# A change to a kernel

A Trainium2 kernel in Tile. Each change is traced through the code before it is run; then its result is given, and at the end why.

## The inputs

From the reference program:

~~~python
D_MODEL = 1024
BATCH = 1
SEQ = 128
DEPTH = 2
DEC_BATCH = 1
DEC_SEQ = 512
PAST_LEN = 128
GRID_W = 64
HEAD_DIM = 64
N_MOD = 6
EPS = 1e-6
ROPE_BASE = 10000.0
NEG = -1e30
MLA_HEADS = 12
Q_LORA = 384
KV_LORA = 256
QK_NOPE = 64
QK_ROPE = 32
V_DIM = 64
MLA_SCALE = (QK_NOPE + QK_ROPE) ** -0.5
MLA_QBLOCK = 128
POOL_WINDOWS = (2, 4, 8, 16)
POOL_GROUP = D_MODEL // 16
POOL_DIM = 4 * POOL_GROUP
NA_HEADS = 8
NA_KH_MAX = 8
NA_KW = 16
NA_QCB = 16
NA_KCB = 32
SWA_HEADS = 8
SWA_KV_HEADS = 2
SWA_GROUP = SWA_HEADS // SWA_KV_HEADS
SWA_WINDOW = 128
SWA_BLOCK = 128
D_FF = 2816
CONV_W = 3
EVEN_IN = Q_LORA + KV_LORA + QK_ROPE + POOL_DIM
ODD_IN = 3 * NA_HEADS * HEAD_DIM + (SWA_HEADS + 2 * SWA_KV_HEADS) * HEAD_DIM
MIX_WIDTH = MLA_HEADS * V_DIM + POOL_DIM
N_EVEN = (DEPTH + 1) // 2
N_ODD = DEPTH // 2
kernel_name = 'hybrid_diffusion_trunk_step'
~~~

The reference program's inputs, by name, type and shape:

~~~text
x_prompt: float32 [1, 128, 1024]
x_sample: float32 [1, 512, 1024]
cache_mla_latent: float32 [1, 1, 128, 288]
cache_na_kv: float32 [1, 1, 128, 2, 8, 64]
cache_swa_kv: float32 [1, 1, 128, 2, 2, 64]
c: float32 [1, 1024]
c_ctx: float32 [1024]
w_mod: float32 [2, 1024, 6144]
b_mod: float32 [2, 6144]
norm_mix: float32 [2, 1024]
norm_ffn: float32 [2, 1024]
norm_final: float32 [1024]
w_in_even: float32 [1, 1024, 928]
mla_q_norm: float32 [1, 384]
mla_kv_norm: float32 [1, 256]
w_uq: float32 [1, 384, 1152]
w_ukv: float32 [1, 256, 1536]
w_pool: float32 [1, 4, 64, 64]
pool_scale: float32 [1, 256]
w_out_even: float32 [1, 1024, 1024]
w_in_odd: float32 [1, 1024, 2304]
na_rpb: float32 [1, 8, 15, 31]
swa_sink: float32 [1, 8]
w_out_odd: float32 [1, 1024, 1024]
w_up: float32 [2, 1024, 5632]
conv_w: float32 [2, 3, 5632]
conv_b: float32 [2, 5632]
w_down: float32 [2, 2816, 1024]
~~~

## The kernel

This version passes the check below. Parts that the changes do not touch are left out, as marked.

~~~python
from collections import deque
from contextlib import ExitStack
import numpy as np
import concourse.bass as bass
from concourse import mybir
F32 = mybir.dt.float32
F32R = mybir.dt.float32r
AF = mybir.ActivationFunctionType
ALU = mybir.AluOpType
AX = mybir.AxisListType
PSUM = bass.MemoryType.PSUM
DRAM = bass.MemoryType.DRAM
P = 128
D = 1024
KT = 8
NS = 512
NP = 128
W = 642
PO = 513
EPS = 1e-6
DFF = 2816
NFF = 22
CHUNKS = ((0, 8), (8, 16), (16, 22))
MH = 12
NEG = -1e30
def Fv(ap):
    return ap.bitcast(F32)
HALF = ((0, 322), (322, 642))
PE = mybir.EngineType.PE
ENGINES = {PE, mybir.EngineType.Activation, mybir.EngineType.DVE, mybir.EngineType.Pool}
class Trunk:
    def __init__(self, tc, i, o):
        self.tc, self.nc, self.i, self.o = tc, tc.nc, i, o
        self.uid = 0
        self.jobs = deque()
        self.done = set()
        self.ready = deque()
        self.since = 0
    def T(self, pool, tag, shape, dt=F32, bufs=1):
        self.uid += 1
        return pool.tile(shape, dt, tag=tag, name=f"{tag}_{self.uid}", bufs=bufs)
    def pool(self, name, **kw):
        return self.tc.tile_pool(name=name, bufs=1, reuse_waits="tile", **kw)
    def PS(self, tag):
        banks, n = self.ptags[tag]
        return self.T(self.pt, tag, [P, 512 * banks], F32, n)
    def split(self, hi, lo, src, lo_engine=None):
        self.nc.scalar.copy(hi, src)
        (lo_engine or self.nc.vector).tensor_sub(lo, src, Fv(hi))
    def load_w(self, src, n, lo_engine=None):
        raw = self.T(self.wp, "raw", [P, n], F32, 3)
        self.nc.sync.dma_start(raw, src)
        hi = self.T(self.wp, "whi", [P, n], F32R, 3)
        lo = self.T(self.wp, "wlo", [P, n], F32R, 3)
        self.split(hi, lo, raw, lo_engine)
        return hi, lo
    def mm3(self, out, terms):
        for _ in self.mm3_steps(out, terms):
            pass
    def mm3_steps(self, out, terms):
        n, k = len(terms) * 3, 0
        for ah, al, bh, bl in terms:
            for l, r in ((ah, bh), (ah, bl), (al, bh)):
                self.pe = self.nc.tensor.matmul(out, lhsT=l, rhs=r, start=k == 0, stop=k == n - 1)
                k += 1
            yield 3 * max(out.shape[1], 256) / 2400
    def proj_steps(self, ps, w, rhs, half, stride=P, off=0, m=P, order=None):
        hi, lo = w
        c0, c1 = HALF[half]
        out = ps[:m, 512 - 322 + c0 : 512 - 322 + c1]
        terms = []
        for k in order or range(len(rhs[half])):
            rh, rl = rhs[half][k]
            a = slice(k * stride + off, k * stride + off + m)
            terms.append((hi[:, a], lo[:, a], rh, rl))
        yield from self.mm3_steps(out, terms)
    def proj_half(self, *a, **kw):
        for _ in self.proj_steps(*a, **kw):
            pass
    def proj(self, w, rhs, **kw):
        ps = self.PS("mm")
        for half in range(2):
            self.proj_half(ps, w, rhs, half, **kw)
        return ps[: kw.get("m", P), 190:832]
    def acts(self):
        return [[None] * KT, [None] * KT]
    def act(self, half):
        w = HALF[half][1] - HALF[half][0]
        return tuple(self.T(self.hp, "h" + "ab"[half], [P, w], F32R, 16) for _ in range(2))
    def add_job(self, key, gen):
        self.jobs.append((key, gen))
    def step(self):
        key, gen = self.jobs[0]
        try:
            return next(gen)
        except StopIteration:
            self.jobs.popleft()
            self.done.add(key)
            return 0.0
    def fill(self, us):
        while us > 0 and self.jobs:
            us -= self.step()
    def need(self, key):
        while key not in self.done:
            self.step()
    def after(self, a, b):
        self.tc.add_manual_dep(a.ins, b.ins.name, mybir.DependencyInfo(mybir.DependencyClass.NoSync, mybir.DependencyReason.DATA),
                               reason="issue order")
    def start(self, pool, h):
# ... lines 110 to 117 left out
        def products(m, k):
            raw = self.T(pool, "mraw", [P, D], F32, 8)
            nc.sync.dma_start(raw, i["w_mod"][0, k * P : (k + 1) * P, m * D : (m + 1) * D])
            for b in range(2):
                c = slice(b * 512, (b + 1) * 512)
                nc.tensor.matmul(rows[m][:2, c], lhsT=self.cs[:, k, :], rhs=raw[:, c], start=k == 0, stop=k == KT - 1)
        def take(m):
            row = self.T(pool, "mrow", [2, D], F32, 2)
            nc.scalar.copy(row[:, 0:512], rows[m][:2, 0:512])
            nc.scalar.copy(row[:, 512:D], rows[m][:2, 512:D])
            return row
        def column(m, row):
            col = self.PS("b")
            for k in range(KT):
                nc.tensor.matmul(col[:, 2 * k : 2 * k + 2], lhsT=row[:, k * P : (k + 1) * P], rhs=self.eye2, start=True, stop=True)
            self.mod_bias(0, m, slice(0, KT), col[:, 0:16].rearrange("p (k v) -> p k v", v=2))
        acc = [None, None]
        for k in range(KT):
            products(1, k)
            nc.sync.dma_start(x[k], i["xT"][:, k, :])
            for half in range(2):
                acc[half] = self.add_sq(pool, f"sq{half}", x[k][:, slice(*HALF[half])], acc[half])
        row = take(1)
        products(0, 0)
        rs = [None, None]
        for half, (a, b) in enumerate(HALF):
            rs[half] = self.rs(pool, acc[half], D, b - a)
            products(0, 1 + half)
            if not half:
                column(1, row)
        ts = [list(self.norm_scale(pool, x, rs[half], half, 0, 1, 16)) for half in range(2)]
        for k in range(3, KT):
            if k > 4:
                self.first_w.append(self.load_w(i["w_in_even"][(5, 6, 0)[k - 5]], D, nc.gpsimd))
            products(0, k)
        column(0, take(0))
        for half in range(2):
            self.norm_shift(h, ts[half], half, 0, 0)
    def mod_bias(self, l, m, ks, col):
        nc = self.nc
        n = ks.stop - ks.start
        b = self.bmod[:, l, m, ks].unsqueeze(2).to_broadcast([P, n, 2])
        dst = self.mod[l][:, m, ks]
        nc.vector.tensor_tensor(out=dst, in0=col, in1=b, op=ALU.add)
        if m in (1, 4):
            g = self.gains[:, 2 * l + (m == 4), ks].unsqueeze(2).to_broadcast([P, n, 2])
            nc.vector.scalar_tensor_tensor(out=dst, in0=dst, scalar=1.0, in1=g, op0=ALU.add, op1=ALU.mult)
    def mod_step(self, pool, l, m, u, k):
        nc = self.nc
        raw = self.T(pool, "mraw", [P, 512], F32, self.mraw)
        c0 = m * D + u * 512
        nc.sync.dma_start(raw, self.i["w_mod"][l, k * P : (k + 1) * P, c0 : c0 + 512])
        if k == 0:
            self.acc = [self.T(pool, f"acc{v}", [P, 512]) for v in range(2)]
        for v in range(2):
            acc, s = self.acc[v], self.cs[:, k, v : v + 1]
            if k == 0:
                nc.scalar.activation(acc, raw, AF.Copy, scale=s)
            elif v and not self.dve_mods:
                t = self.T(pool, "mt", [P, 512], F32, 2)
                nc.scalar.activation(t, raw, AF.Copy, scale=s)
                nc.gpsimd.tensor_add(acc, acc, t)
            else:
                nc.vector.scalar_tensor_tensor(out=acc, in0=raw, scalar=s, in1=acc, op0=ALU.mult, op1=ALU.add)
        if k < KT - 1:
            return
        red = self.T(self.cp, "mred", [P, 2, 16], F32, 3)
        for v in range(2):
            tr = self.T(pool, "mt", [P, 512], F32, 2)
            nc.vector.transpose(tr, self.acc[v])
            nc.vector.tensor_reduce(out=red[:, v, :], in_=tr.rearrange("p (c i) -> p c i", i=32), op=ALU.add, axis=AX.X)
        self.ready.append((l, m, u, red))
    def mod_finish(self, ps_tag):
        while self.ready:
            l, m, u, red = self.ready.popleft()
            col = self.PS(ps_tag)
            for q in range(4):
                mm = self.nc.tensor.matmul(col[:, 0:8], lhsT=self.sel[:, q, :], rhs=red[:, :, q::4], start=q == 0, stop=q == 3)
                self.after(mm, self.pe)
            self.mod_bias(l, m, slice(4 * u, 4 * u + 4), col[:, 0:8].rearrange("p (v k) -> p k v", v=2))
    def mods(self, pool, ps_tag, n):
        for _ in range(n):
            if self.todo:
                self.mod_step(pool, *self.todo.popleft())
            self.since = 0 if not self.ready else self.since + 1
            if self.since > 4:
                self.mod_finish(ps_tag)
    def rs(self, pool, acc, d, n, ps_tag="b"):
        nc = self.nc
        v = self.PS(ps_tag)[:, 0:n]
        nc.tensor.matmul(v, lhsT=self.ones, rhs=acc, start=True, stop=True)
        r = self.T(pool, "r", [P, 322], F32, 2)[:, :n]
        q = self.T(pool, "r2", [P, 322], F32, 1)[:, :n]
        pre = nc.scalar.preload_act_table_set("natural_log_exp_and_others")
        self.after(pre, self.squared)
        ln = nc.scalar.activation(r, v, AF.Ln, scale=1.0 / d, bias=self.eps)
        self.after(ln, pre)
        nc.scalar.activation(r, r, AF.Exp, scale=-0.5)
        nc.vector.tensor_mul(q, r, r)
        nc.vector.scalar_tensor_tensor(out=q, in0=v, scalar=EPS * d, in1=q, op0=ALU.add, op1=ALU.mult)
        nc.vector.tensor_scalar(out=q, in0=q, scalar1=-0.5 / d, scalar2=1.5, op0=ALU.mult, op1=ALU.add)
        nc.vector.tensor_mul(r, r, q)
        return r
    def add_sq(self, pool, tag, src, acc, engine=None):
        sq = self.T(pool, tag, [P, 322], F32, 2 if tag == "sqz" else 3)[:, : src.shape[1]]
        self.squared = self.nc.scalar.activation(sq, src, AF.Square)
        if acc is not None:
            (engine or self.nc.vector).tensor_add(sq, acc, sq)
        return sq
    def norm_half(self, pool, h, x, acc, half, l, ms, ma, bufs=2):
        rs = self.rs(pool, acc, D, HALF[half][1] - HALF[half][0])
        self.norm_shift(h, self.norm_scale(pool, x, rs, half, l, ma, bufs), half, l, ms)
    def parts(self, half):
        c0, c1 = HALF[half]
        for v, a, b in ((0, c0, min(c1, NS)), (1, max(c0, PO), min(c1, PO + NP))):
            if b > a:
                yield v, slice(a - c0, b - c0)
    def norm_scale(self, pool, x, rs, half, l, ma, bufs):
        c0, c1 = HALF[half]
        for k in range(KT):
            t = self.T(pool, "nt", [P, 322], F32, bufs)
            for v, c in self.parts(half):
                self.nc.vector.scalar_tensor_tensor(out=t[:, c], in0=x[k][:, c0:c1][:, c], scalar=self.mod[l][:, ma, k, v : v + 1],
                                                    in1=rs[:, c], op0=ALU.mult, op1=ALU.mult)
            yield t
    def norm_shift(self, h, ts, half, l, ms):
        nc = self.nc
        for k, t in enumerate(ts):
            hi, lo = self.act(half)
            if half:
                nc.gpsimd.memset(Fv(hi)[:, 190:320:129], 0.0)
                nc.gpsimd.memset(Fv(lo)[:, 190:320:129], 0.0)
            for v, c in self.parts(half):
                ss = self.mod[l][:, ms, k, v : v + 1]
                nc.scalar.activation(hi[:, c], t[:, c], AF.Identity, bias=ss)
                nc.vector.scalar_tensor_tensor(out=lo[:, c], in0=t[:, c], scalar=ss, in1=Fv(hi[:, c]), op0=ALU.add, op1=ALU.subtract)
            h[half][k] = (hi, lo)
    def add_x(self, l, m, j, xt, ps, a0, a1):
        nc = self.nc
        for v, a, b in ((0, a0, min(a1, NS)), (1, max(a0, PO), min(a1, PO + NP))):
            if b > a:
                nc.vector.scalar_tensor_tensor(out=xt[:, a:b], in0=ps[:, a:b], scalar=self.mod[l][:, m, j, v : v + 1],
                                               in1=xt[:, a:b], op0=ALU.mult, op1=ALU.add)
    def out_proj(self, pool, l, oT, xsrc, after):
        nc = self.nc
        x, w, h = [], [], self.acts()
        with self.pool(f"wout{l}") as wpool:
            for half in range(2):
                acc = None
                for j in range(KT):
                    if not half:
                        xt = self.T(pool, "x", [P, W], F32, 8)
                        nc.sync.dma_start(xt, xsrc[:, j, :])
                        x.append(xt)
                        raw = self.T(self.wp, "raw", [P, D], F32, 3)
                        nc.sync.dma_start(raw, self.i["w_out"][l, j])
                        if j < 3:
                            w.append([self.T(self.wp, t, [P, D], F32R, 3) for t in ("whi", "wlo")])
                        else:
                            w.append([self.T(wpool, "wo", [P, D], F32R, 10) for _ in range(2)])
                        self.split(*w[j], raw)
                    ps = self.PS("mm")
                    self.proj_half(ps, w[j], oT, half, order=(6, 7, 0, 1, 2, 3, 4, 5) if l == 0 else range(KT))
                    self.add_x(l, 2, j, x[j], ps[:, 190:832], *HALF[half])
                    acc = self.add_sq(pool, f"sq{half}", x[j][:, slice(*HALF[half])], acc)
                    after()
                self.mod_finish("b")
                self.norm_half(pool, h, x, acc, half, l, 3, 4)
        return x, h
    def lead(self, jobs, rhs, n):
        n = min(n, len(jobs))
        first = []
        for load, _ in jobs[:n]:
            ps, w = self.PS("mm"), load()
            self.proj_half(ps, w, rhs, 0)
            first.append((ps, w))
        for j, (load, evac) in enumerate(jobs):
            if j < n:
                ps, w = first[j]
                self.proj_half(ps, w, rhs, 1)
                evac(ps[:, 190:832])
            else:
                evac(self.proj(load(), rhs))
    def ffn(self, pool, l, h, x, after, tail):
        with self.pool(f"ffn_in{l}") as pi:
            self.ffn_body(pool, pi, l, h, x, after, tail)
    def ffn_body(self, pool, pi, l, h, x, after, tail):
        nc = self.nc
        cw, cb = self.convw[:, l], self.convb[:, l]
        g, half_done = {}, {}
        def evac(f, side, ps):
            j = side * NFF + f
            u = self.T(pi, "u", [P, W], F32, 4)
            nc.scalar.activation(u, ps, AF.Identity, scale=cw[:, j, 1:2], bias=cb[:, j : j + 1])
            nc.vector.scalar_tensor_tensor(out=u[:, 1:W], in0=ps[:, 0 : W - 1], scalar=cw[:, j, 0:1], in1=u[:, 1:W],
                                           op0=ALU.mult, op1=ALU.add)
            nc.vector.scalar_tensor_tensor(out=u[:, 0 : W - 1], in0=ps[:, 1:W], scalar=cw[:, j, 2:3], in1=u[:, 0 : W - 1],
                                           op0=ALU.mult, op1=ALU.add)
            if side == 0:
                half_done[f] = u
                return
            a = half_done.pop(f)
            nc.scalar.activation(u, u, AF.Silu)
            nc.vector.tensor_mul(a, a, u)
            hi = self.T(pi, "g", [P, W], F32R, 18)
            lo = self.T(pi, "g", [P, W], F32R, 18)
            self.split(hi, lo, a)
            g[f] = (hi, lo)
            after()
        def up(f, side):
            return (lambda: self.load_w(self.i["w_up"][l, f, side], D), lambda ps: evac(f, side, ps))
        for f0, f1 in CHUNKS:
            jobs = [up(f, side) for f in range(f0, f1) for side in range(2)]
            self.lead(jobs, h, 3 if f0 == 0 else 0)
            rhs = [[tuple(t[:, slice(*HALF[half])] for t in g[f]) for f in range(f0, f1)] for half in range(2)]
            load = lambda j: self.load_w(self.i["w_down"][l, j, :, f0 * P : f1 * P], (f1 - f0) * P)
            if f1 < NFF:
                for j in range(KT):
                    ps = self.proj(load(j), rhs)
                    self.add_x(l, 5, j, x[j], ps, 0, W)
                continue
            for half in range(2):
                acc = None
                for j in range(KT):
                    ps = self.PS("mm")
                    self.proj_half(ps, load(j), rhs, half)
                    self.add_x(l, 5, j, x[j], ps[:, 190:832], *HALF[half])
                    acc = self.add_sq(pool, f"sq{half}", x[j][:, slice(*HALF[half])], acc)
                tail(half, acc)
    def mla_in(self, pool, h):
        nc, i, o = self.nc, self.i, self.o
        with self.pool("mla_in") as pa:
            z = {}
            def keep(key):
                def evac(ps):
                    t = self.T(pa, "z", [P, W], F32, 6)
                    self.last = nc.scalar.copy(t, ps)
                    z[key] = t
                    if key in ("q2", "c1"):
                        ks = [z[key[0] + str(k)] for k in range(int(key[1]) + 1)]
                        r = self.T(pa, "rs", [P, W], F32, 2)
                        for a, b in HALF:
                            acc = None
                            for t in ks:
                                acc = self.add_sq(pa, "sqz", t[:, a:b], acc)
                            nc.vector.tensor_copy(r[:, a:b], self.rs(pa, acc, P * len(ks), b - a))
                        {"q2": queries, "c1": latents}[key](ks, r)
                return evac
            def queries(ks, rs):
                for k, t in enumerate(ks):
                    nc.vector.scalar_tensor_tensor(out=t, in0=t, scalar=self.gq[:, k : k + 1], in1=rs, op0=ALU.mult, op1=ALU.mult)
                    self.split(*self.qan[k], t)
            def latents(ks, rs):
                for k, t in enumerate(ks):
                    l32 = self.T(pa, "lat32", [P, 768], F32, 2)
                    nc.sync.dma_start(l32[:, 512:640], i["lat_ctx"][:, k, :])
                    for c, d in ((slice(0, NS), slice(0, NS)), (slice(PO, PO + NP), slice(640, 768))):
                        nc.vector.scalar_tensor_tensor(out=l32[:, d], in0=t[:, c], scalar=self.gkv[:, k : k + 1], in1=rs[:, c],
                                                       op0=ALU.mult, op1=ALU.mult)
                    nc.sync.dma_start(o["lat"][:, k, :], l32[:, 640:768])
                    self.split(*self.lat[k], l32)
            def rotary(ps):
                ktab = self.T(self.wp, "raw", [32, 2, NS], F32, 3)
                nc.sync.dma_start(ktab, i["ktab"])
                kr32 = self.T(self.wp, "raw", [32, 768], F32, 3)
                nc.sync.dma_start(kr32[:, 512:640], i["kr_ctx"])
                t = self.T(pa, "rs", [P, W], F32, 2)
                nc.vector.tensor_mul(kr32[:, 0:NS], ps[0:32, 0:NS], ktab[:, 0, :])
                nc.vector.tensor_mul(t[0:32, 0:NS], ps[32:64, 0:NS], ktab[:, 1, :])
                nc.vector.tensor_add(kr32[:, 0:NS], kr32[:, 0:NS], t[0:32, 0:NS])
                nc.scalar.copy(kr32[:, 640:768], ps[0:32, PO : PO + NP])
                nc.sync.dma_start(o["kr"], kr32[:, 640:768])
                krh, krl = (self.T(self.wp, t, [32, 768], F32R, 3) for t in ("whi", "wlo"))
                self.split(krh, krl, kr32)
                for kh, kl in self.K:
                    for r in (64, 96):
                        nc.sync.dma_start(Fv(kh[r : r + 32, :]), Fv(krh))
                        nc.sync.dma_start(Fv(kl[r : r + 32, :]), Fv(krl))
            wi = lambda j: lambda: self.first_w.pop(0) if j in (5, 6, 0) else self.load_w(i["w_in_even"][j], D)
            pooled = self.pool_window(pa)
            jobs = [(wi(5), lambda ps: pooled(0, ps)), (wi(6), lambda ps: pooled(1, ps))]
            jobs += [(wi(j), keep(key)) for j, key in ((0, "c0"), (1, "c1"), (2, "q0"), (3, "q1"), (4, "q2"))]
            def with_mods(jobs):
                return [(load, lambda ps, e=evac: (e(ps), self.mods(pa, "b", 3))) for load, evac in jobs]
            self.lead(with_mods(jobs[:4]), h, 3)
            rotary(self.proj(self.load_w(i["w_kr"], 512), h, stride=64, m=64))
            self.mods(pa, "b", 3)
            self.lead(with_mods(jobs[4:]), h, 0)
            for k, m in enumerate(self.pm):
                hi, lo = (self.T(self.mp, "q", [P, W], F32R, 6) for _ in range(2))
                self.after(nc.scalar.copy(hi, m), self.last)
                nc.vector.tensor_sub(lo, m, Fv(hi))
                self.pw.append((hi, lo))
    def pool_window(self, pa):
        nc, i = self.nc, self.i
        L = 8 + NS + 8 + NP + 8
        inv = self.T(pa, "inv", [P, 2, W])
        nc.sync.dma_start(inv, i["invcnt"])
        def f(k, z):
            x = self.T(pa, "px", [P, L])
            nc.gpsimd.memset(x, 0.0)
            xs, xp = x[:, 8 : 8 + NS], x[:, 528 : 528 + NP]
            nc.scalar.copy(xs, z[:, 0:NS])
            nc.scalar.copy(xp, z[:, PO : PO + NP])
            s = self.T(pa, "ps1", [P, L])
            s2 = self.T(pa, "ps2", [P, L])
            nc.gpsimd.tensor_add(s[:, 0 : L - 1], x[:, 0 : L - 1], x[:, 1:L])
            if k == 0:
                nc.scalar.copy(s2[0:64, 0 : L - 3], s[0:64, 0 : L - 3])
                nc.gpsimd.tensor_add(s2[64:P, 0 : L - 3], s[64:P, 0 : L - 3], s[64:P, 2 : L - 1])
            else:
                nc.gpsimd.tensor_add(s2[:, 0 : L - 3], s[:, 0 : L - 3], s[:, 2 : L - 1])
                nc.gpsimd.tensor_add(s[:, 0 : L - 7], s2[:, 0 : L - 7], s2[:, 4 : L - 3])
                nc.scalar.copy(s2[0:64, 0 : L - 7], s[0:64, 0 : L - 7])
                nc.gpsimd.tensor_add(s2[64:P, 0 : L - 15], s[64:P, 0 : L - 15], s[64:P, 8 : L - 7])
            m = self.T(pa, "z", [P, W], F32, 6)
            nc.gpsimd.memset(m[:, 512:642:129], 0.0)
            for c, b, n, xx in ((slice(0, NS), 8, NS, xs), (slice(PO, PO + NP), 528, NP, xp)):
                for r, w in ((slice(0, 64), (2, 8)[k]), (slice(64, P), (4, 16)[k])):
                    nc.gpsimd.tensor_tensor(out=m[r, c], in0=s2[r, b - w // 2 : b - w // 2 + n], in1=inv[r, k, c], op=ALU.mult)
                nc.gpsimd.tensor_sub(m[:, c], m[:, c], xx)
            self.pm.append(m)
        return f
    def pool_mix(self, k, oT, tag):
        wb, (hi, lo) = self.wpool, self.pw[k]
        for half, (a, b) in enumerate(HALF):
            ps = self.PS(tag)[:, 0 : b - a]
            c = slice(k * P, (k + 1) * P)
            self.mm3(ps, [(wb[0][:, c], wb[1][:, c], hi[:, a:b], lo[:, a:b])])
            y = self.T(self.mp, "q32", [P, 322], F32, 2)[:, 0 : b - a]
            self.nc.scalar.activation(y, ps, AF.Copy, scale=self.pscale[:, k : k + 1])
            oT[half][6 + k] = self.act(half)
            self.split(*oT[half][6 + k], y)
            yield 0.4
    def put_act(self, oT, k, src, lo_engine=None):
        for half, (a, b) in enumerate(HALF):
            oT[half][k] = self.act(half)
            self.split(*oT[half][k], src[:, a:b], lo_engine)
    def fetch(self, src, n, pool=None, tags=("whi", "wlo"), bufs=3):
        raw = self.T(self.wp, "raw", [P, n], F32, 3)
        self.nc.sync.dma_start(raw, src)
        def parts():
            hi, lo = (self.T(pool or self.wp, t, [P, n], F32R, bufs) for t in tags)
            self.split(hi, lo, raw, self.nc.gpsimd)
            return hi, lo
        return parts
    def mla_k(self, pair, part):
        hi, lo = self.wk
        c0, c1 = ((0, 512), (512, 768))[part]
        ps = self.PS("tr")
        self.mm3(ps[:, 0 : c1 - c0], [(hi[:, k * P : (k + 1) * P], lo[:, k * P : (k + 1) * P],
                                       self.lat[k][0][:, c0:c1], self.lat[k][1][:, c0:c1]) for k in range(2)])
        for j in range(2):
            kh, kl = self.K[(2 * pair + j) % 3]
            self.split(kh[0:64, c0:c1], kl[0:64, c0:c1], ps[64 * j : 64 * j + 64, 0 : c1 - c0])
    def mla_q(self, hd, half):
        nc = self.nc
        if half == 0:
            self.Q[hd] = tuple(self.T(self.mp, "q", [P, W], F32R, 6) for _ in range(2))
        (a, b), (wh, wl), q = HALF[half], self.wq[hd // 2], self.Q[hd]
        ps = self.PS("tr")[:, 0 : b - a]
        off = (hd % 2) * P
        self.mm3(ps, [(wh[:, k * 256 + off : k * 256 + off + P], wl[:, k * 256 + off : k * 256 + off + P],
                       self.qan[k][0][:, a:b], self.qan[k][1][:, a:b]) for k in range(3)])
        t = self.T(self.mp, "q32", [P, 322], F32, 2)[:, 0 : b - a]
        nc.vector.tensor_mul(t, ps, self.qtab[:, a:b])
        return lambda: self.split(q[0][:, a:b], q[1][:, a:b], t, nc.gpsimd)
    def mla_v(self, pool, g, tt):
        wh, wl = self.wv
        a = slice(tt * P, (tt + 1) * P)
        ps = self.PS("tr")[:, 0:256]
        self.mm3(ps, [(self.lat[k][0][:, a], self.lat[k][1][:, a], wh[:, k * 256 : (k + 1) * 256], wl[:, k * 256 : (k + 1) * 256])
                      for k in range(2)])
        v = self.T(pool, "v", [P, 4, 2, 64], F32R, 12)
        self.split(v[:, :, 0, :], v[:, :, 1, :], ps.rearrange("p (h d) -> p h d", d=64))
        self.V[g, tt] = v
    def mla_fetch(self, pool):
        i = self.i
        wk = self.fetch(i["w_uk"][0], 256, pool, ("wkh", "wkl"), 2)
        wp = self.fetch(i["w_pool"], 256, pool, ("wkh", "wkl"), 2)
        wv = self.fetch(i["w_uv"][0], 512)
        self.wk, self.wpool, self.wv = wk(), wp(), wv()
        self.wq = {pair: self.fetch(i["w_uq"][pair], 768)() for pair in range(2)}
    def mla(self, pool, oT):
        nc, i = self.nc, self.i
        class Unit:
            pass
        def scores(u, j):
            (qh, ql), (kh, kl) = self.Q[u.hd], self.K[u.hd % 3]
            a = slice((2 * u.hf + j) * P, (2 * u.hf + j + 1) * P)
            ps = u.ps = self.PS("sc")
            for c0 in (0, 320):
                self.mm3(ps[:, 192 + c0 : 512 + c0], [(qh[:, a], ql[:, a], kh[:, c0 : c0 + 320], kl[:, c0 : c0 + 320])])
            if u.hf and j:
                a = slice(PO, PO + NP)
                self.mm3(ps[:, 832:960], [(qh[:, a], ql[:, a], kh[:, 640:768], kl[:, 640:768])])
            nc.vector.tensor_reduce(out=u.nm[:, j : j + 1], in_=ps[:, 192:832], op=ALU.max, axis=AX.X, negate=True)
            if u.hf and j:
                nc.vector.tensor_reduce(out=u.nm[:, 2:3], in_=ps[:, 832:960], op=ALU.max, axis=AX.X, negate=True)
        def exps(u, j):
            p_ = self.T(pool, "p", [P, 640], F32, 4)
            nc.scalar.activation(p_, u.ps[:, 192:832], AF.Exp, bias=u.nm[:, j : j + 1], accum_out=u.s[:, j : j + 1])
            u.p.append(p_)
            if u.hf and j:
                p_ = self.T(pool, "pp", [P, P], F32, 2)
                nc.scalar.activation(p_, u.ps[:, 832:960], AF.Exp, bias=u.nm[:, 2:3], accum_out=u.s[:, 2:3])
                u.p.append(p_)
        def normed(u, j):
            for j in (1, 2) if u.hf and j else (j,):
                nc.vector.reciprocal(u.s[:, j : j + 1], u.s[:, j : j + 1])
                p_ = u.p[j]
                nc.gpsimd.tensor_tensor(out=p_, in0=p_, in1=u.s[:, j : j + 1].to_broadcast(list(p_.shape)), op=ALU.mult)
        def turn(u, c):
            src = [u.p[j][:, kt * P : (kt + 1) * P] for kt in range(2 * c, min(2 * c + 2, 5)) for j in range(2)]
            if c == 2 and u.hf:
                src.append(u.p[2])
            tp = self.PS("tr")
            for j, p_ in enumerate(src):
                nc.tensor.transpose(tp[:, j * P : (j + 1) * P], p_, self.ident)
            n = len(src) * P
            u.t[c] = tuple(self.T(pool, "pt", [P, 512], F32R, 6) for _ in range(2))
            nc.scalar.copy(u.t[c][0][:, 0:n], tp[:, 0:n])
            return lambda: nc.vector.tensor_sub(u.t[c][1][:, 0:n], tp[:, 0:n], Fv(u.t[c][0][:, 0:n]))
        def weigh(u, c):
            if c == 0:
                u.o = self.PS("o")
            for j, kt in enumerate(range(2 * c, min(2 * c + 2, 5))):
                v = self.V[u.hd // 4, kt][:, u.hd % 4].rearrange("p a d -> p (a d)")
                for e in range(2):
                    nc.tensor.matmul(u.o[:, 0:256], lhsT=v, rhs=u.t[c][e][:, 256 * j : 256 * j + 256],
                                     start=kt == 0 and e == 0, stop=kt == 4 and e == 1)
            if c == 2 and u.hf:
                v = self.V[u.hd // 4, 5][:, u.hd % 4].rearrange("p a d -> p (a d)")
                for e in range(2):
                    nc.tensor.matmul(u.o[:, 256:384], lhsT=v, rhs=u.t[c][e][:, 256:384], start=e == 0, stop=e == 1)
        def outputs(u):
            n = 384 if u.hf else 256
            if u.hd % 2 == 0 and not u.hf:
                self.o32 = self.T(pool, "o32", [P, W], F32, 2)
                nc.gpsimd.memset(self.o32[:, 512:642:129], 0.0)
            r = (u.hd % 2) * 64
            t = self.T(pool, "ot", [64, 384])
            nc.scalar.copy(t[:, 0:n], u.o[64:128, 0:n])
            nc.vector.tensor_add(self.o32[r : r + 64, 256 * u.hf : 256 * u.hf + 256], u.o[0:64, 0:256], t[:, 0:256])
            if u.hf:
                nc.vector.tensor_add(self.o32[r : r + 64, PO : PO + NP], u.o[0:64, 256:384], t[:, 256:384])
        for part in range(2):
            self.mla_k(0, part)
        for tt in range(6):
            self.mla_v(pool, 0, tt)
        for k in range(2):
            for _ in self.pool_mix(k, oT, "tr"):
                pass
        for hd in range(2):
            for half in range(2):
                self.mla_q(hd, half)()
        loads = {}
        for pair in range(2, 6):
            loads[4 * pair - 8, 4 * pair - 6] = lambda pair=pair: self.fetch(i["w_uq"][pair], 768), lambda w, pair=pair: self.wq.update({pair: w})
        for pair in range(1, 6):
            loads[4 * pair - 6, 4 * pair - 4] = (lambda pair=pair: self.fetch(i["w_uk"][pair], 256, pool, ("wkh", "wkl"), 2),
                                                 lambda w: setattr(self, "wk", w))
        for g in range(1, 3):
            loads[8 * g - 9, 8 * g - 7] = lambda g=g: self.fetch(i["w_uv"][g], 512), lambda w: setattr(self, "wv", w)
        pending = {}
        def weights(t, when):
            for (a, b), (get, put) in sorted(loads.items()):
                if when == 0 and a == t:
                    pending[a, b] = get()
                elif when == 1 and b == t:
                    put(pending.pop((a, b))())
        for t in (-2, -1):
            weights(t, 0)
        u1 = u2 = None
        for t in range(2 * MH + 2):
# ... lines 593 to 606 left out
            if u1:
                lo = turn(u1, 0)
            if u:
                exps(u, 0)
            if u1:
                lo()
            if u:
                scores(u, 1)
                normed(u, 0)
            if u1:
                lo = turn(u1, 1)
            if u:
                exps(u, 1)
            if u1:
                lo()
            q = None
            if hd + 2 < MH:
# ... lines 624 to 638 left out
            if u2 and u2.hd % 2 and u2.hf:
                self.put_act(oT, u2.hd // 2, self.o32, nc.gpsimd)
            u2, u1 = u1, u
    def bias_table(self, pool, dpool):
        nc, i = self.nc, self.i
        r8 = pool.tile([120, 63], F32, name="rpb_sb")
        nc.sync.dma_start(r8, i["rpb"].rearrange("h d c -> (h d) c"))
        nc.vector.tensor_scalar(out=r8, in0=r8, scalar1=8.0, scalar2=None, op0=ALU.mult)
        rpb = dpool.tile([8, 15, 63], F32, name="rpb_x8")
        nc.sync.dma_start(rpb.rearrange("h d c -> (h d) c"), r8)
        tab = dpool.tile([16, 8, 15, 48], F32, name="rpb_cols")
        for qc in range(16):
            nc.sync.dma_start(tab[qc], rpb[:, :, 15 - qc : 63 - qc])
        full = dpool.tile([P, 8, 8, 48], F32, name="rpb_full")
# ... lines 653 to 655 left out
    def odd(self, pool, h, oT, bias_full, psums):
        nc, i, o = self.nc, self.i, self.o
        wi = lambda j: self.load_w(i["w_in_odd"][j], D)
        nat = lambda ap: ap.rearrange("p (r b c) -> p b r c", r=8, b=4, c=16)
        blk = lambda ap: ap.rearrange("p (b r c) -> p b r c", b=4, r=8, c=16)
        zt = lambda: self.T(pool, "z", [P, 640], F32, 3)
        self.rtab = self.T(pool, "rtab", [P, 2, NS])
        nc.sync.dma_start(self.rtab, i["rtab"])
        zt(), self.T(pool, "q", [P, 640], F32R, 4), self.T(pool, "k", [P, 768], F32R, 4)
        V = self.T(pool, "v", [P, 6, 10, 2, 64], F32R)
        raw = self.T(self.wp, "raw", [P, 10, 64], F32, 3)
        nc.sync.dma_start(raw, i["vc"])
        self.split(V[:, 4, :, 0, :], V[:, 4, :, 1, :], raw, nc.gpsimd)
        def evac(ps, is_na):
            z = zt()
            if is_na:
                nc.scalar.copy(blk(z[:, 0:NS]), nat(ps[:, 0:NS]))
            else:
                nc.scalar.copy(z[:, 0:NS], ps[:, 0:NS])
            nc.scalar.copy(z[:, NS:640], ps[:, PO : PO + NP])
            return z
        def rope(ps):
            z, y = zt(), zt()
            nc.vector.stream_shuffle(y[:, 0:NS], ps[:, 0:NS], mask=[c ^ 16 for c in range(32)])
            nc.vector.tensor_mul(z[:, 0:NS], ps[:, 0:NS], self.rtab[:, 0])
            nc.scalar.copy(z[:, NS:640], ps[:, PO : PO + NP])
            nc.gpsimd.tensor_mul(y[:, 0:NS], y[:, 0:NS], self.rtab[:, 1])
            nc.gpsimd.tensor_add(z[:, 0:NS], z[:, 0:NS], y[:, 0:NS])
            return z
# ... lines 685 to 696 left out
        def make_q(z):
            out = []
            for j in range(2):
                q = self.T(pool, "q", [P, 640], F32R, 4)
                r = slice(64 * j, 64 * j + 64)
                other = slice(64 - 64 * j, P - 64 * j)
                nc.scalar.copy(q[r], z[r])
                nc.vector.tensor_sub(q[other], z[r], Fv(q[r]))
                out.append(q)
            return out
# ... lines 707 to 721 left out
        def z_job(j, use):
            ps, w = self.PS("mm"), wi(j)
            for half in range(2):
                yield from self.proj_steps(ps, w, h, half)
            use(ps[:, 190:832])
        def use_q(key, is_na):
            def f(ps):
                zs[key] = make_q(evac(ps, True) if is_na else rope(ps))
            return f
        def use_k(key, is_na):
            def f(ps):
                z = evac(ps, True) if is_na else rope(ps)
                dst = o["na_k"][:, key[1], :] if is_na else o["sw_k"]
                nc.sync.dma_start(dst, z[:, NS:640])
                zs[key] = make_k(z, 2 * key[1] if is_na else 8)
            return f
# ... lines 738 to 748 left out
        self.done |= {("k", 0), ("q", 0)}
        def bias_of(pa, hd):
            bt = self.bias[hd % 2]
            braw = self.T(self.wp, "raw", [P, 8, 48], F32, 3)
            nc.sync.dma_start(braw, bias_full[:, hd])
            for v0, d0, n, m0 in ((0, 1, 2, 0), (3, 0, 3, 2), (7, 0, 2, 5)):
                nc.gpsimd.tensor_tensor(out=bt[:, v0 : v0 + n],
                                        in0=braw[:, :, 16 * d0 : 16 * (d0 + n)].rearrange("p r (v c) -> p v r c", c=16),
                                        in1=self.nmask[:, m0 : m0 + n].rearrange("p v (r c) -> p v r c", c=16), op=ALU.add)
            fl = bt.rearrange("p v r c -> p (v r c)")
            return [fl[:, 0:384], fl[:, 256:768], fl[:, 256:768], fl[:, 768:1152]]
# ... lines 760 to 784 left out
        def turn(u, kt):
            q0, q1 = (0, 4) if kt == 4 else (max(0, kt - 1), min(4, kt + 2))
            tp = self.PS("tr")
            for j, b in enumerate(range(q0, q1)):
                c = u["at"][b][kt]
                nc.tensor.transpose(tp[:, j * P : (j + 1) * P], u["p"][b][:, c : c + P], self.ident)
            n = (q1 - q0) * P
            ph = self.T(pool, "pt", [P, 512], F32R, 6)[:, 0:n]
            pl = self.T(pool, "pt", [P, 512], F32R, 6)[:, 0:n]
            self.split(ph, pl, tp[:, 0:n])
            u[kt] = (ph, pl, slice(q0 * P, q1 * P))
# ... lines 796 to 836 left out
        def prompt_turn(u):
            tp = self.PS("tr")
            for j in range(2):
                nc.tensor.transpose(tp[:, j * P : (j + 1) * P], u["pp"][:, j], self.ident)
            ph = self.T(pool, "pt", [P, 512], F32R, 6)[:, 0:256]
            pl = self.T(pool, "pt", [P, 512], F32R, 6)[:, 0:256]
            self.split(ph, pl, tp[:, 0:256])
            u["pt"] = (ph, pl)
        def prompt_weigh(u):
            ops = self.PS("tr")
            for j in range(2):
                v = V[:, 5, u["pv"][j]].rearrange("p a d -> p (a d)")
                for e in range(2):
                    nc.tensor.matmul(ops[:, j * P : (j + 1) * P], lhsT=v, rhs=u["pt"][e][:, j * P : (j + 1) * P], start=e == 0, stop=e == 1)
            t = self.T(pool, "ot", [64, NS])[:, 0:256]
            nc.scalar.copy(t, ops[64:128, 0:256])
            for j in range(2):
                nc.vector.tensor_add(u["po"][64 * j : 64 * j + 64, PO : PO + NP], ops[0:64, j * P : (j + 1) * P], t[:, j * P : (j + 1) * P])
        def run(pa, heads, prev, masks_of):
            for hd in heads:
# ... lines 857 to 863 left out
                Q = zs[("q", pr)]
                lh = hd % 8
                K = zs[("k", pr)][hd % 2] if na else zs["ksw"][lh // 4]
# ... lines 867 to 882 left out
                if u["last"]:
                    KK = zs[("k", pr)] if na else [K, K]
# ... lines 885 to 921 left out
    def psums(self, spec):
        st = ExitStack()
        self.uid += 1
        self.pt = st.enter_context(self.pool(f"psum{self.uid}", space=PSUM))
        self.ptags = spec
        return st
    def run(self):
        tc, nc, i, o = self.tc, self.nc, self.i, self.o
        with ExitStack() as st:
# ... lines 931 to 933 left out
            dpool = st.enter_context(tc.tile_pool(name="dram", bufs=1, space=DRAM))
            def const(name, shape, queue=nc.gpsimd):
                t = cp.tile(shape, F32, name=name)
                queue.dma_start(t, i[name])
                return t
# ... lines 939 to 944 left out
            self.ones = cp.tile([P, P], F32, name="ones")
            nc.vector.memset(self.ones, 1.0)
            self.eps = cp.tile([P, 1], F32, name="eps")
            nc.vector.memset(self.eps, EPS)
            self.mod = [cp.tile([P, 6, KT, 2], F32, name=f"mod{l}") for l in range(2)]
            xd = dpool.tile([P, KT, W], F32, name="x_mid")
# ... lines 951 to 962 left out
            self.nsink = cp.tile([P, 8], F32, name="nsink")
# ... lines 964 to 982 left out
            with self.psums(wide), self.pool("ffn0") as pool:
# ... lines 984 to 988 left out
                nh = self.acts()
                def tail(half, acc):
                    if half:
                        for k in range(KT):
                            nc.sync.dma_start(xd[:, k, :], x[k])
                    self.mod_finish("b")
                    self.norm_half(pool, nh, x, acc, half, 1, 0, 1)
# ... lines 996 to 999 left out
            with self.psums(wide), self.pool("ffn1") as pool:
                x, h = self.out_proj(pool, 1, oT, xd, lambda: None)
                def tail(half, acc):
                    a, b = HALF[half]
                    rs = self.rs(pool, acc, D, b - a)
                    for k in range(KT):
                        y = self.T(pool, "y", [P, 322], F32, 4)[:, 0 : b - a]
                        nc.vector.scalar_tensor_tensor(out=y, in0=x[k][:, a:b], scalar=self.gains[:, 4, k : k + 1], in1=rs,
                                                       op0=ALU.mult, op1=ALU.mult)
                        nc.sync.dma_start(o["y"][:, k, a:b], y)
                self.ffn(pool, 1, h, x, lambda: None, tail)
def _rope(n, r, grid=64):
    half, nf = r // 2, r // 4
    t = np.arange(n)
    f = (10000.0 ** (-np.arange(nf, dtype=np.float32) / np.float32(nf))).astype(np.float32)
    cos = np.zeros((r, n), np.float32)
    sin = np.zeros((r, n), np.float32)
    for j in range(r):
        pos = (t // grid if j < half else t % grid).astype(np.float32)
        ang = pos * f[j % nf]
        cos[j] = np.cos(ang)
        sin[j] = np.sin(ang) * (-1.0 if (j % half) < nf else 1.0)
    return cos, sin
# ... lines 1023 to 1043 left out
    inv = np.zeros((P, 2, W), np.float32)
    for g, w in enumerate((2, 4, 8, 16)):
        for n, c0 in ((NS, 0), (NP, PO)):
# ... lines 1047 to 1064 left out
def _cols(w, idx=None):
    if idx is not None:
        w = w[:, idx]
    k, m = w.shape
    return w.reshape(k // P, P, m).transpose(1, 0, 2).reshape(P, -1)
def _vec(v):
    v = v.reshape(*v.shape[:-1], -1, P)
    return np.moveaxis(v, -1, 0)
# ... lines 1073 to 1085 left out
    tiles = [384 + ar(128), 512 + ar(128), ar(128), 128 + ar(128), 256 + ar(128), 672 + ar(128), 800 + ar(128)]
# ... lines 1087 to 1096 left out
    wp = g("w_pool")[0]
# ... lines 1098 to 1123 left out
_OUTS = {"y": (P, KT, W), "lat": (P, 2, P), "kr": (32, P), "na_k": (P, 4, P), "na_v": (P, 512), "sw_k": (P, P), "sw_v": (P, P)}
def kernel(**inputs):
# ... lines 1126 to 1130 left out
    for name, v in {**_layout(inputs), **_constants()}.items():
        v = np.ascontiguousarray(v)
        arrays[f"in_{name}_dram"] = v
        ins[name] = nc.dram_tensor(f"in_{name}_dram", v.shape, mybir.dt.from_np(v.dtype), kind="ExternalInput").ap()
    for name, shape in _OUTS.items():
        outs[name] = nc.dram_tensor(f"out_{name}_dram", shape, F32, kind="ExternalOutput").ap()
# ... lines 1137 to 1142 left out
    lat = np.concatenate([tok(r["lat"]), r["kr"].T], 1)
# ... lines 1144 to 1149 left out
~~~

## The check

Each version is built for the chip and then run in the instruction-level simulator with its race detector on. The run must end, and the outputs must be finite and agree with the reference within bounds. A version can fail by a data race, a semaphore race, a deadlock, NaN or inf, wrong values, a read of memory that it has not written, or a refusal by the build. The simulator fills memory that was never written with NaN and refuses most reads of bytes that still belong to an earlier tile. Tile gives a tile its slot at its first write; tiles of one tag take their slots in the order in which the code first writes them, while other ready work may be reordered; a deadlock over slots is found when the kernel is built.

## Change 1, to the kernel above

~~~diff
--- before.py
+++ after.py
@@ -347,62 +347,67 @@
     def mla_in(self, pool, h):
         nc, i, o = self.nc, self.i, self.o
         with self.pool("mla_in") as pa:
-            z = {}
+            pooled = self.pool_window(pa)
+            ktab = self.T(pa, "ktab", [32, 2, NS])
+            nc.sync.dma_start(ktab, i["ktab"])
+            kr32 = self.T(pa, "kr32", [32, 768])
+            nc.sync.dma_start(kr32[:, 512:640], i["kr_ctx"])
+            ctx = self.T(pa, "ctx", [P, 2, P])
+            nc.sync.dma_start(ctx, i["lat_ctx"])
+            z, acc = {}, {}
             def keep(key):
+                kind, k = key[0], int(key[1])
                 def evac(ps):
                     t = self.T(pa, "z", [P, W], F32, 6)
                     self.last = nc.scalar.copy(t, ps)
                     z[key] = t
-                    if key in ("q2", "c1"):
-                        ks = [z[key[0] + str(k)] for k in range(int(key[1]) + 1)]
-                        r = self.T(pa, "rs", [P, W], F32, 2)
-                        for a, b in HALF:
-                            acc = None
-                            for t in ks:
-                                acc = self.add_sq(pa, "sqz", t[:, a:b], acc)
-                            nc.vector.tensor_copy(r[:, a:b], self.rs(pa, acc, P * len(ks), b - a))
-                        {"q2": queries, "c1": latents}[key](ks, r)
+                    for half, c in enumerate(HALF):
+                        acc[kind, half] = self.add_sq(pa, "sqz", t[:, slice(*c)], acc.get((kind, half)))
+                    if key not in ("q2", "c1"):
+                        return
+                    for half, (a, b) in enumerate(HALF):
+                        rs = self.rs(pa, acc[kind, half], P * (k + 1), b - a)
+                        for j in range(k + 1):
+                            t, g = z[kind + str(j)][:, a:b], (self.gq if kind == "q" else self.gkv)[:, j : j + 1]
+                            nc.vector.scalar_tensor_tensor(out=t, in0=t, scalar=g, in1=rs, op0=ALU.mult, op1=ALU.mult)
+                            (queries if kind == "q" else latents)(half, j, t)
                 return evac
-            def queries(ks, rs):
-                for k, t in enumerate(ks):
-                    nc.vector.scalar_tensor_tensor(out=t, in0=t, scalar=self.gq[:, k : k + 1], in1=rs, op0=ALU.mult, op1=ALU.mult)
-                    self.split(*self.qan[k], t)
-            def latents(ks, rs):
-                for k, t in enumerate(ks):
-                    l32 = self.T(pa, "lat32", [P, 768], F32, 2)
-                    nc.sync.dma_start(l32[:, 512:640], i["lat_ctx"][:, k, :])
-                    for c, d in ((slice(0, NS), slice(0, NS)), (slice(PO, PO + NP), slice(640, 768))):
-                        nc.vector.scalar_tensor_tensor(out=l32[:, d], in0=t[:, c], scalar=self.gkv[:, k : k + 1], in1=rs[:, c],
-                                                       op0=ALU.mult, op1=ALU.mult)
-                    nc.sync.dma_start(o["lat"][:, k, :], l32[:, 640:768])
-                    self.split(*self.lat[k], l32)
+            def queries(half, k, t):
+                hi, lo = self.qan[k]
+                self.split(hi[:, slice(*HALF[half])], lo[:, slice(*HALF[half])], t)
+            def latents(half, k, t):
+                hi, lo = self.lat[k]
+                c0 = HALF[half][0]
+                if half == 0:
+                    self.split(hi[:, 512:640], lo[:, 512:640], ctx[:, k, :])
+                for v, c in self.parts(half):
+                    n = c.stop - c.start
+                    d = slice(c0, c0 + n) if v == 0 else slice(640, 768)
+                    self.split(hi[:, d], lo[:, d], t[:, c])
+                    if v:
+                        nc.sync.dma_start(o["lat"][:, k, :], t[:, c])
             def rotary(ps):
-                ktab = self.T(self.wp, "raw", [32, 2, NS], F32, 3)
-                nc.sync.dma_start(ktab, i["ktab"])
-                kr32 = self.T(self.wp, "raw", [32, 768], F32, 3)
-                nc.sync.dma_start(kr32[:, 512:640], i["kr_ctx"])
-                t = self.T(pa, "rs", [P, W], F32, 2)
+                t = self.T(pa, "krt", [32, NS])
                 nc.vector.tensor_mul(kr32[:, 0:NS], ps[0:32, 0:NS], ktab[:, 0, :])
-                nc.vector.tensor_mul(t[0:32, 0:NS], ps[32:64, 0:NS], ktab[:, 1, :])
-                nc.vector.tensor_add(kr32[:, 0:NS], kr32[:, 0:NS], t[0:32, 0:NS])
+                nc.vector.tensor_mul(t, ps[32:64, 0:NS], ktab[:, 1, :])
+                nc.vector.tensor_add(kr32[:, 0:NS], kr32[:, 0:NS], t)
                 nc.scalar.copy(kr32[:, 640:768], ps[0:32, PO : PO + NP])
                 nc.sync.dma_start(o["kr"], kr32[:, 640:768])
-                krh, krl = (self.T(self.wp, t, [32, 768], F32R, 3) for t in ("whi", "wlo"))
-                self.split(krh, krl, kr32)
-                for kh, kl in self.K:
+                first = self.K[0]
+                self.split(first[0][64:96, :], first[1][64:96, :], kr32)
+                for j, pair in enumerate(self.K):
                     for r in (64, 96):
-                        nc.sync.dma_start(Fv(kh[r : r + 32, :]), Fv(krh))
-                        nc.sync.dma_start(Fv(kl[r : r + 32, :]), Fv(krl))
+                        for src, dst in zip(first, pair):
+                            if j or r > 64:
+                                nc.sync.dma_start(Fv(dst[r : r + 32, :]), Fv(src[64:96, :]))
             wi = lambda j: lambda: self.first_w.pop(0) if j in (5, 6, 0) else self.load_w(i["w_in_even"][j], D)
-            pooled = self.pool_window(pa)
-            jobs = [(wi(5), lambda ps: pooled(0, ps)), (wi(6), lambda ps: pooled(1, ps))]
-            jobs += [(wi(j), keep(key)) for j, key in ((0, "c0"), (1, "c1"), (2, "q0"), (3, "q1"), (4, "q2"))]
-            def with_mods(jobs):
-                return [(load, lambda ps, e=evac: (e(ps), self.mods(pa, "b", 3))) for load, evac in jobs]
-            self.lead(with_mods(jobs[:4]), h, 3)
+            jobs = [(wi(5), lambda ps: pooled(0, ps), 4), (wi(6), lambda ps: pooled(1, ps), 4)]
+            jobs += [(wi(j), keep(key), n) for j, key, n in ((0, "c0", 4), (1, "c1", 4), (2, "q0", 4), (3, "q1", 0), (4, "q2", 0))]
+            jobs = [(load, lambda ps, e=evac, n=n: (e(ps), self.mods(pa, "b", n))) for load, evac, n in jobs]
+            self.lead(jobs[:4], h, 3)
             rotary(self.proj(self.load_w(i["w_kr"], 512), h, stride=64, m=64))
-            self.mods(pa, "b", 3)
-            self.lead(with_mods(jobs[4:]), h, 0)
+            self.mods(pa, "b", 4)
+            self.lead(jobs[4:], h, 0)
             for k, m in enumerate(self.pm):
                 hi, lo = (self.T(self.mp, "q", [P, W], F32R, 6) for _ in range(2))
                 self.after(nc.scalar.copy(hi, m), self.last)
@@ -411,9 +416,9 @@
     def pool_window(self, pa):
         nc, i = self.nc, self.i
         L = 8 + NS + 8 + NP + 8
-        inv = self.T(pa, "inv", [P, 2, W])
-        nc.sync.dma_start(inv, i["invcnt"])
         def f(k, z):
+            inv = self.T(pa, "inv", [P, W])
+            nc.sync.dma_start(inv, i["invcnt"][:, k, :])
             x = self.T(pa, "px", [P, L])
             nc.gpsimd.memset(x, 0.0)
             xs, xp = x[:, 8 : 8 + NS], x[:, 528 : 528 + NP]
@@ -423,18 +428,18 @@
             s2 = self.T(pa, "ps2", [P, L])
             nc.gpsimd.tensor_add(s[:, 0 : L - 1], x[:, 0 : L - 1], x[:, 1:L])
             if k == 0:
-                nc.scalar.copy(s2[0:64, 0 : L - 3], s[0:64, 0 : L - 3])
+                nc.gpsimd.tensor_copy(s2[0:64, 0 : L - 3], s[0:64, 0 : L - 3])
                 nc.gpsimd.tensor_add(s2[64:P, 0 : L - 3], s[64:P, 0 : L - 3], s[64:P, 2 : L - 1])
             else:
                 nc.gpsimd.tensor_add(s2[:, 0 : L - 3], s[:, 0 : L - 3], s[:, 2 : L - 1])
                 nc.gpsimd.tensor_add(s[:, 0 : L - 7], s2[:, 0 : L - 7], s2[:, 4 : L - 3])
-                nc.scalar.copy(s2[0:64, 0 : L - 7], s[0:64, 0 : L - 7])
+                nc.gpsimd.tensor_copy(s2[0:64, 0 : L - 7], s[0:64, 0 : L - 7])
                 nc.gpsimd.tensor_add(s2[64:P, 0 : L - 15], s[64:P, 0 : L - 15], s[64:P, 8 : L - 7])
             m = self.T(pa, "z", [P, W], F32, 6)
             nc.gpsimd.memset(m[:, 512:642:129], 0.0)
             for c, b, n, xx in ((slice(0, NS), 8, NS, xs), (slice(PO, PO + NP), 528, NP, xp)):
                 for r, w in ((slice(0, 64), (2, 8)[k]), (slice(64, P), (4, 16)[k])):
-                    nc.gpsimd.tensor_tensor(out=m[r, c], in0=s2[r, b - w // 2 : b - w // 2 + n], in1=inv[r, k, c], op=ALU.mult)
+                    nc.gpsimd.tensor_tensor(out=m[r, c], in0=s2[r, b - w // 2 : b - w // 2 + n], in1=inv[r, c], op=ALU.mult)
                 nc.gpsimd.tensor_sub(m[:, c], m[:, c], xx)
             self.pm.append(m)
         return f
@@ -493,11 +498,9 @@
         self.V[g, tt] = v
     def mla_fetch(self, pool):
         i = self.i
-        wk = self.fetch(i["w_uk"][0], 256, pool, ("wkh", "wkl"), 2)
-        wp = self.fetch(i["w_pool"], 256, pool, ("wkh", "wkl"), 2)
-        wv = self.fetch(i["w_uv"][0], 512)
-        self.wk, self.wpool, self.wv = wk(), wp(), wv()
-        self.wq = {pair: self.fetch(i["w_uq"][pair], 768)() for pair in range(2)}
+        wk, wv, wp = self.fetch(i["w_uk"][0], 256), self.fetch(i["w_uv"][0], 512), self.fetch(i["w_pool"], 256)
+        self.wk, self.wv, self.wpool = wk(), wv(), wp()
+        self.wq = {pair: self.fetch(i["w_uq"][pair], 768) for pair in range(2)}
     def mla(self, pool, oT):
         nc, i = self.nc, self.i
         class Unit:
@@ -568,8 +571,9 @@
         for k in range(2):
             for _ in self.pool_mix(k, oT, "tr"):
                 pass
-        for hd in range(2):
-            for half in range(2):
+        self.wq = {pair: w() for pair, w in self.wq.items()}
+        for half in range(2):
+            for hd in range(2):
                 self.mla_q(hd, half)()
         loads = {}
         for pair in range(2, 6):
~~~

### Trace

1. The diff, in order.
   - `mla_in` head: `pool_window` moves up. `ktab` [32,2,512], `kr32` [32,768] and `ctx` [128,2,128] become own tags in `pa`, each loaded early. `acc` becomes a dict over (kind, half).
   - `keep`: each evacuation squares both halves at once (tag `sqz`). On "q2" and "c1" it forms `rs` per half and scales `z` in place.
   - `queries`, `latents`: work per half. `lat32` and tag `rs` go away, and `o["lat"]` is stored from `t`.
   - `rotary`: new tag `krt`. The split goes straight into partitions 64:96 of `self.K[0]`, then DMAs copy onward.
   - Job list: the count of mods per evacuation varies.
   - `pool_window`: `inv` is loaded per k; two copies move to GpSimd.
   - `mla_fetch`, `mla`: `wk`, `wv` and `wpool` take `whi`/`wlo`. The `wq` splits come later, and the half/head loops swap.

2. Space in `pa`, per partition. Added are `ktab` 4096, `kr32` 3072, `ctx` 1024 and `krt` 2048, or 10240 bytes. Removed are `rs` 2×2568, `lat32` 2×3072 and half of `inv` (2568), or 13848 bytes. The pool shrinks.

3. `sqz` slots. The unchanged allocation is `sq = self.T(pool, tag, [P, 322], F32, 2 if tag == "sqz" else 3)`, so this tag has two slots. How many are alive at once under the new loop?
   - In the old code one half ran to its end: square of c0 in slot 0, square of c1 in slot 1, then `tensor_add(sq, acc, sq)` released slot 0. Two were enough there.
   - In the new code, key "c0", half 0: `acc.get(("c", 0))` is None, so tile A takes slot 0 and is stored as `acc["c", 0]`.
   - Key "c0", half 1: tile B takes slot 1 and is stored as `acc["c", 1]`. Neither A nor B has yet met its last reader.
   - Key "c1", half 0: tile C is first written by `self.nc.scalar.activation(sq, src, AF.Square)`. C needs a slot.

4. Can a slot come free for C? A's remaining reader is `tensor_add(sq, acc, sq)` with sq = C and acc = A. It reads C, so it depends on C's Square, which needs the slot. B's remaining reader is the add for "c1", half 1, whose own `sq` is tile D. D is first written after C, because tiles of one tag are first written in code order. D would need a slot as well. C therefore waits for A or B, A waits for C, and B waits for D, which waits behind C. No reordering of other ready work can break this cycle.

5. Could another tag or pool serve C? All calls in `keep` pass `pa` and "sqz" for both kinds, and `add_sq` lies outside the diff. `lead(jobs[:4], h, 3)` evacuates 5, 6, c0 and c1 in that order, with no `rs` call on these accumulators between c0 and c1. So nothing consumes A or B earlier, and the cycle stands.

6. `latents` columns. `parts(0)` gives v = 0, slice(0, 322), so d = 0:322. `parts(1)` gives v = 0, slice(0, 190), so d = 322:512, and v = 1, slice(191, 319), so d = 640:768. The context fills 512:640 at half 0. All 768 columns of `self.lat[k]` get a writer, and `t[:, c]` for v = 1 is `z` columns 513:641. `queries` covers 0:322 and 322:642.

7. `rotary`: `self.split(first[0][64:96, :], first[1][64:96, :], kr32)` issues `tensor_sub` with in0 = `kr32` at partition 0 and in1 = `Fv(hi)` at partition 64. Both are SBUF tensor inputs, in quadrants 0 and 2. The Trainium skill's VectorE page says that the compiler back end refuses a `tensor_tensor` whose SBUF inputs start at different partitions (NCC_IBIR297). The old code split at partition 0 and moved the result by DMA, so this pairing is new. Where does it fall in the order? Tile orders later instructions that could hang with such an instruction instead of rejecting it while tracing, and the back end works on a program that the scheduler has already ordered. It is a second fault, behind the slot cycle, only if the back end checks this pair as that page says.

8. `rotary`'s DMAs: for j = 0 only r = 96 is written, from 64:96 of the same tile; for other j, both 64 and 96. Source and destination rows do not overlap. Writers and readers are tracked tiles.

9. `pool_window`: the GpSimd copy writes `s2[0:64]` from `s[0:64]`, both in SBUF, which that engine reaches. For k = 1 the following add reads `s[64:P]`, written by the earlier add; Tile carries those dependencies. `inv`, with one slot, is reloaded for k = 1 after the k = 0 multiplies release it, and `inv[r, c]` fits its [128,642] shape.

10. Mods: before, eight calls of 3 made 24. Now 4 for each of 5, 6, c0, c1 and q0, plus 4 after `rotary` and 0 for q1 and q2, again make 24.

11. `whi` in `mla_fetch`: `wk`, `wv` and `wpool` fill the three slots. The `wq` splits now follow `mla_k(0, part)`, `mla_v(pool, 0, tt)` and both `pool_mix` passes, the last uses of those tiles before replacement. The two `wq` tiles reuse the slots of `wk` and `wv`, and `wv` for g = 1 at t = 1 reuses the third. The raws of `wq` reuse the raw slots of `wk` and `wv`, already split. This closes.

12. Tag "q", six slots: `pw` holds four and Q[0] takes two. Q[1] takes the slots of `pw[0]`, released by `pool_mix(0)`, which precedes `mla_q`. The loop swap allocates both heads at half 0 and adds no further demand.

13. Weighing: the cycle of steps 3 to 5 holds on every schedule and is expected when Tile assigns slots, before any simulation. The two-quadrant subtraction of step 7 would come up after scheduling, if the back end checks it. The forecast is that the build stops on a deadlock over the `sqz` slots at the evacuation of "c1".

Verdict before the run: it deadlocks (chance of passing: 3 in 100).

### Result

The version deadlocked.

~~~text
DeadlockException: Deadlock detected!
Tile sqz_175_791 (needed by I-792, InstActivation from kernel.py::223) is waiting for a slot of tag 'sqz' of pool 'mla_in' (bufs=2); all of that tag's slots are held by sqz_161_706, sqz_162_708.
Tile z_227_1163 (needed by I-1164, InstTensorCopy from kernel.py::362) is waiting for a slot of tag 'z' of pool 'mla_in' (bufs=6); all of that tag's slots are held by z_141_586, z_152_649, z_160_704, z_174_789, z_206_1016, z_220_1100.
Tile raw_299_1443 (needed by I-1444, InstDMACopy from kernel.py::463) is waiting for a slot of tag 'raw' of pool 'weights' (bufs=3); all of that tag's slots are held by raw_250_1245, raw_251_1247, raw_298_1441.
If the tiles on a line above must be live at the same time, raise bufs= for their tag or give some of them another tag.
  line 1141, in kernel: with _tile.TileContext(nc) as tc:
~~~

## Trying a fix

Steps 3 to 5 found it: sqz_161_706 and sqz_162_708 are tiles A and B, sqz_175_791 is C. The waits of z_227_1163 and raw_299_1443 follow from it. A third slot is needed; step 7's subtraction is mended by placing kr32 and krt at partition 64.

~~~diff
--- before.py
+++ after.py
@@ -220,5 +220,5 @@
         return r
     def add_sq(self, pool, tag, src, acc, engine=None):
-        sq = self.T(pool, tag, [P, 322], F32, 2 if tag == "sqz" else 3)[:, : src.shape[1]]
+        sq = self.T(pool, tag, [P, 322], F32, 3)[:, : src.shape[1]]
         self.squared = self.nc.scalar.activation(sq, src, AF.Square)
         if acc is not None:
@@ -351,5 +351,5 @@
             ktab = self.T(pa, "ktab", [32, 2, NS])
             nc.sync.dma_start(ktab, i["ktab"])
-            kr32 = self.T(pa, "kr32", [32, 768])
+            kr32 = self.T(pa, "kr32", [96, 768])[64:96]
             nc.sync.dma_start(kr32[:, 512:640], i["kr_ctx"])
             ctx = self.T(pa, "ctx", [P, 2, P])
@@ -388,5 +388,5 @@
                         nc.sync.dma_start(o["lat"][:, k, :], t[:, c])
             def rotary(ps):
-                t = self.T(pa, "krt", [32, NS])
+                t = self.T(pa, "krt", [96, NS])[64:96]
                 nc.vector.tensor_mul(kr32[:, 0:NS], ps[0:32, 0:NS], ktab[:, 0, :])
                 nc.vector.tensor_mul(t, ps[32:64, 0:NS], ktab[:, 1, :])
~~~

C takes the third slot, its add frees A, and D takes A's slot; q0, q1 and q2 repeat that. The z and raw tiles then get their slots as c0, c1 and the wq raws are released. One slot adds 1288 bytes against the 3608 saved, and 96 rows cost no more bytes per partition. Both inputs of each SBUF pair in rotary now start at 64. Left-out lines remain the risk. Chance of passing: 87 in 100.

The patched version passed the check.

The build and run pass, so three `sqz` slots remove the cycle; the patched version was not run on a chip. The patch cures the fault for the check and gives up no part of the change, at the price of one slot. The move of `kr32` and `krt` to partition 64 was not run alone, so the pass does not prove that the check needed it.

## Why change 1 failed

What decides is that a tag has `bufs` slots, its tiles are first written in code order, and a slot comes free only after its tile's last access, here a read; the check text states the order, and the message the slots. Before the change each half's sum was carried through all its tiles and read by `rs` before the other half began, so two slots sufficed.

On a chip. The build stops while the instructions are being ordered, so no program exists and nothing reaches a chip.

The trace in hindsight. Steps 3 to 5 decided it. Step 7's "It is a second fault, behind the slot cycle" is confirmed by no printed run: the first build stopped before that point, and the patched version no longer pairs partitions 0 and 64. The rule of the VectorE page still speaks for the move. The sums hold: 10240 bytes added, 13848 removed, 24 mods both ways, 768 latent columns covered. Step 11's "`wv` for g = 1 at t = 1" rests partly on the left-out loop body of `mla`. The passing run agrees with what steps 6, 8 and 9 expect, for the check only, and for step 8 with `kr32` at its new partitions.

To carry over. When a loop is changed so that several running sums of one tag stay open across calls, count the tiles alive at the next first write against that tag's `bufs`, and check whether the release of each held tile depends on the tile that is waiting, or on a tile of that tag that is first written after it.
